# Regrouped prefetch of the first layer's remaining modulation weights, with a new spread of their products over attention and projection

A Trainium2 kernel in raw Bass, reviewed for correctness before it was run.

## The reference

~~~python
import math
import jax, jax.numpy as jnp
from jax import lax
import numpy as np
D_MODEL = 1024
BATCH = 1
SEQ = 256
DEPTH = 4
GRID_W = 64
CTX_LEN = 256
N_MIXERS = 3
N_A = (DEPTH + 2) // 3
N_B = (DEPTH + 1) // 3
N_C = DEPTH // 3
DA_HEADS = 8
DA_HEAD_DIM = D_MODEL // (2 * DA_HEADS)
Q_BLOCK = 128
RET_HEADS = 4
RET_QK_DIM = D_MODEL // RET_HEADS
RET_V_DIM = 2 * RET_QK_DIM
RET_CHUNK = 128
NA_HEADS = 16
NA_HEAD_DIM = D_MODEL // NA_HEADS
NA_KH = 8
NA_KW = 16
FFN_HIDDEN = -(-8 * D_MODEL // (3 * 256)) * 256
ROPE_BASE = 10000.0
EPS = 1e-6
F32 = jnp.float32
kernel_name = 'hybrid_diffattn_retention_natten_prefix_trunk'
def _rms(x):
    x32 = x.astype(F32)
    return x32 * lax.rsqrt(jnp.mean(x32 * x32, axis=-1, keepdims=True) + EPS)
def rms_norm(x, g):
    return (_rms(x) * g.astype(F32)).astype(x.dtype)
def modulate(x, g, shift, scale):
    return rms_norm(x, g) * (1 + scale) + shift
def ada_mod(cond, w, b):
    m = jax.nn.silu(cond) @ w + b
    return [a[:, None, :] for a in jnp.split(m, 6, axis=-1)]
def axial_rope(x, rows, cols):
    d = x.shape[-1]
    f = d // 4
    inv = ROPE_BASE ** (-jnp.arange(f, dtype=F32) / f)
    ang = jnp.concatenate([rows.astype(F32)[:, None] * inv, cols.astype(F32)[:, None] * inv], axis=-1)[:, None, :]
    cos, sin = jnp.cos(ang), jnp.sin(ang)
    x32 = x.astype(F32)
    x1, x2 = x32[..., : d // 2], x32[..., d // 2:]
    return jnp.concatenate([x1 * cos - x2 * sin, x1 * sin + x2 * cos], axis=-1).astype(x.dtype)
def swiglu(h, w_in, w_out):
    a, b = jnp.split(h @ w_in, 2, axis=-1)
    return (jax.nn.silu(a) * b) @ w_out
def _diff_core(q, k, v, lam, scale):
    s = jnp.einsum('bqnd,bknd->bnqk', q, k).astype(F32) * scale
    p = jax.nn.softmax(s, axis=-1)
    b, n, tq, tk = p.shape
    p = p.reshape(b, n // 2, 2, tq, tk)
    a = p[:, :, 0] - lam * p[:, :, 1]
    return jnp.einsum('bhqk,bkhe->bqhe', a.astype(v.dtype), v)
def diff_attention(hx, hz, w_qkv, w_o, lam_p, subln_g, lam_init, rows, cols, need_ctx):
    B, L, D = hx.shape
    H, dh = DA_HEADS, DA_HEAD_DIM
    def qkv(h):
        T = h.shape[1]
        q, k, v = jnp.split(h @ w_qkv, 3, axis=-1)
        return q.reshape(B, T, 2 * H, dh), k.reshape(B, T, 2 * H, dh), v.reshape(B, T, H, 2 * dh)
    qx, kx, vx = qkv(hx)
    qz, kz, vz = qkv(hz)
    qx = axial_rope(qx, rows, cols)
    kx = axial_rope(kx, rows, cols)
    lp = lam_p.astype(F32)
    lam = jnp.exp(jnp.sum(lp[0] * lp[1])) - jnp.exp(jnp.sum(lp[2] * lp[3])) + lam_init
    scale = dh ** -0.5
    k_all = jnp.concatenate([kx, kz], axis=1)
    v_all = jnp.concatenate([vx, vz], axis=1)
    nb = L // Q_BLOCK
    qb = jnp.moveaxis(qx.reshape(B, nb, Q_BLOCK, 2 * H, dh), 1, 0)
    ox = lax.map(lambda qi: _diff_core(qi, k_all, v_all, lam, scale), qb)
    ox = jnp.moveaxis(ox, 0, 1).reshape(B, L, H, 2 * dh)
    def finish(o):
        o = rms_norm(o, subln_g) * (1.0 - lam_init)
        return o.reshape(B, o.shape[1], H * 2 * dh) @ w_o
    out_x = finish(ox)
    out_z = finish(_diff_core(qz, kz, vz, lam, scale)) if need_ctx else None
    return out_x, out_z
def _retention_scan(q, k, v, log_g, S0, inclusive):
    B, T, H, dk = q.shape
    dv = v.shape[-1]
    C = RET_CHUNK
    n = T // C
    def chunks(a):
        return jnp.moveaxis(a.astype(F32).reshape(B, n, C, H, a.shape[-1]), 1, 0)
    idx = jnp.arange(C, dtype=F32)
    diff = idx[:, None] - idx[None, :]
    mask = (diff >= 0) if inclusive else (diff > 0)
    dmat = jnp.where(mask[None], jnp.exp(jnp.maximum(diff, 0.0)[None] * log_g[:, None, None]), 0.0)
    xi = jnp.exp((idx[:, None] + 1.0) * log_g[None, :])
    zeta = jnp.exp((C - 1.0 - idx)[:, None] * log_g[None, :])
    decay_c = jnp.exp(C * log_g)
    def step(S, inp):
        qc, kc, vc = inp
        s = jnp.einsum('bihd,bjhd->bhij', qc, kc) * dmat
        o = jnp.einsum('bhij,bjhe->bihe', s, vc) + jnp.einsum('bihd,bhde->bihe', qc, S) * xi[None, :, :, None]
        S = S * decay_c[None, :, None, None] + jnp.einsum('bjhd,bjhe->bhde', kc * zeta[None, :, :, None], vc)
        return S, o
    S, o = lax.scan(step, S0, (chunks(q), chunks(k), chunks(v)))
    return jnp.moveaxis(o, 0, 1).reshape(B, T, H, dv), S
def retention(hx, hz, w_in, w_o, decay_logit, rows, cols, need_ctx):
    B = hx.shape[0]
    H, dk, dv = RET_HEADS, RET_QK_DIM, RET_V_DIM
    def proj(h):
        T = h.shape[1]
        q, k, v, g = jnp.split(h @ w_in, [H * dk, 2 * H * dk, 2 * H * dk + H * dv], axis=-1)
        return q.reshape(B, T, H, dk), k.reshape(B, T, H, dk) * dk ** -0.5, v.reshape(B, T, H, dv), g
    qx, kx, vx, gx = proj(hx)
    qz, kz, vz, gz = proj(hz)
    qx = axial_rope(qx, rows, cols)
    kx = axial_rope(kx, rows, cols)
    log_g = jax.nn.log_sigmoid(decay_logit.astype(F32))
    S0 = jnp.zeros((B, H, dk, dv), F32)
    def flip(a):
        return a[:, ::-1]
    oz_f, Sz_f = _retention_scan(qz, kz, vz, log_g[0], S0, True)
    ox_f, _ = _retention_scan(qx, kx, vx, log_g[0], Sz_f, True)
    oz_b, Sz_b = _retention_scan(flip(qz), flip(kz), flip(vz), log_g[1], S0, False)
    ox_b, _ = _retention_scan(flip(qx), flip(kx), flip(vx), log_g[1], Sz_b, False)
    def finish(o, g):
        T = o.shape[1]
        o = _rms(o).reshape(B, T, H * dv).astype(g.dtype)
        return (jax.nn.silu(g) * o) @ w_o
    out_x = finish(ox_f + flip(ox_b), gx)
    out_z = finish(oz_f + flip(oz_b), gz) if need_ctx else None
    return out_x, out_z
def neighborhood_attention(hx, hz, w_qkv, w_o, rpb, need_ctx):
    B, L, D = hx.shape
    H, dh = NA_HEADS, NA_HEAD_DIM
    R = L // GRID_W
    W = GRID_W
    kh = min(NA_KH, R)
    kw = NA_KW
    scale = dh ** -0.5
    def qkv(h):
        T = h.shape[1]
        q, k, v = jnp.split(h @ w_qkv, 3, axis=-1)
        return q.reshape(B, T, H, dh), k.reshape(B, T, H, dh), v.reshape(B, T, H, dh)
    qx, kx, vx = qkv(hx)
    qz, kz, vz = qkv(hz)
    kg = kx.reshape(B, R, W, H, dh)
    vg = vx.reshape(B, R, W, H, dh)
    col = jnp.arange(W)
    cs = jnp.clip(col - kw // 2, 0, W - kw)
    col_ok = (col[None, :] >= cs[:, None]) & (col[None, :] < cs[:, None] + kw)
    dc_idx = jnp.clip(col[None, :] - col[:, None] + NA_KW - 1, 0, 2 * NA_KW - 2)
    rpb32 = rpb.astype(F32)
    def row_block(args):
        r, qr = args
        rs = jnp.clip(r - kh // 2, 0, R - kh)
        kb = lax.dynamic_slice_in_dim(kg, rs, kh, axis=1)
        vb = lax.dynamic_slice_in_dim(vg, rs, kh, axis=1)
        dr_idx = rs + jnp.arange(kh) - r + NA_KH - 1
        bias = rpb32[:, dr_idx[:, None, None], dc_idx[None, :, :]]
        bias = jnp.where(col_ok[None, None], bias, -jnp.inf).transpose(0, 2, 1, 3)
        s_lat = jnp.einsum('bqhd,bkwhd->bhqkw', qr, kb).astype(F32) * scale + bias
        s_ctx = jnp.einsum('bqhd,bnhd->bhqn', qr, kz).astype(F32) * scale
        s = jnp.concatenate([s_lat.reshape(B, H, W, kh * W), s_ctx], axis=-1)
        p = jax.nn.softmax(s, axis=-1).astype(vb.dtype)
        p_lat = p[..., : kh * W].reshape(B, H, W, kh, W)
        return (jnp.einsum('bhqkw,bkwhd->bqhd', p_lat, vb)
                + jnp.einsum('bhqn,bnhd->bqhd', p[..., kh * W:], vz))
    qg = jnp.moveaxis(qx.reshape(B, R, W, H, dh), 1, 0)
    ox = lax.map(row_block, (jnp.arange(R), qg))
    out_x = jnp.moveaxis(ox, 0, 1).reshape(B, L, D) @ w_o
    out_z = None
    if need_ctx:
        s = jnp.einsum('bqhd,bkhd->bhqk', qz, kz).astype(F32) * scale
        p = jax.nn.softmax(s, axis=-1).astype(vz.dtype)
        oz = jnp.einsum('bhqk,bkhd->bqhd', p, vz)
        out_z = oz.reshape(B, oz.shape[1], D) @ w_o
    return out_x, out_z
def setup_inputs(seed: int = 0) -> dict:
    key = jax.random.key(seed)
    ks = jax.random.split(key, 24)
    D = D_MODEL
    def nrm(k, shape, s):
        return jax.random.normal(k, shape, F32) * s
    gamma0 = 1.0 - 2.0 ** (-5.0 - jnp.arange(RET_HEADS, dtype=F32))
    decay_base = jnp.log(gamma0) - jnp.log1p(-gamma0)
    ret_in_w = 2 * RET_HEADS * RET_QK_DIM + 2 * RET_HEADS * RET_V_DIM
    return {
        'x': nrm(ks[0], (BATCH, SEQ, D), 1.0),
        'c': nrm(ks[1], (BATCH, D), 1.0),
        'ctx': nrm(ks[2], (BATCH, CTX_LEN, D), 1.0),
        'c_ctx': nrm(ks[3], (D,), 1.0),
        'w_ada': nrm(ks[4], (DEPTH, D, 6 * D), 0.5 * D ** -0.5),
        'b_ada': nrm(ks[5], (DEPTH, 6 * D), 0.02),
        'norm_g': 1.0 + nrm(ks[6], (DEPTH, 2, D), 0.02),
        'ffn_in': nrm(ks[7], (DEPTH, D, 2 * FFN_HIDDEN), D ** -0.5),
        'ffn_out': nrm(ks[8], (DEPTH, FFN_HIDDEN, D), FFN_HIDDEN ** -0.5),
        'final_g': 1.0 + nrm(ks[9], (D,), 0.02),
        'da_w_qkv': nrm(ks[10], (N_A, D, 3 * D), D ** -0.5),
        'da_w_o': nrm(ks[11], (N_A, D, D), D ** -0.5),
        'da_lambda': nrm(ks[12], (N_A, 4, DA_HEAD_DIM), 0.1),
        'da_subln': 1.0 + nrm(ks[13], (N_A, 2 * DA_HEAD_DIM), 0.02),
        'ret_w_in': nrm(ks[14], (N_B, D, ret_in_w), D ** -0.5),
        'ret_w_o': nrm(ks[15], (N_B, RET_HEADS * RET_V_DIM, D), (RET_HEADS * RET_V_DIM) ** -0.5),
        'ret_decay': decay_base[None, None, :] + nrm(ks[16], (N_B, 2, RET_HEADS), 0.1),
        'na_w_qkv': nrm(ks[17], (N_C, D, 3 * D), D ** -0.5),
        'na_w_o': nrm(ks[18], (N_C, D, D), D ** -0.5),
        'na_rpb': nrm(ks[19], (N_C, NA_HEADS, 2 * NA_KH - 1, 2 * NA_KW - 1), 0.02),
    }
def reference(x, c, ctx, c_ctx, w_ada, b_ada, norm_g, ffn_in, ffn_out, final_g,
              da_w_qkv, da_w_o, da_lambda, da_subln,
              ret_w_in, ret_w_o, ret_decay,
              na_w_qkv, na_w_o, na_rpb):
    B, L, D = x.shape
    t = jnp.arange(L)
    rows = t // GRID_W
    cols = t % GRID_W
    z = ctx
    cz = c_ctx[None, :]
    ia = ib = ic = 0
    for li in range(DEPTH):
        kind = li % N_MIXERS
        need_ctx = li < DEPTH - 1
        sh1, sc1, gt1, sh2, sc2, gt2 = ada_mod(c, w_ada[li], b_ada[li])
        zsh1, zsc1, zgt1, zsh2, zsc2, zgt2 = ada_mod(cz, w_ada[li], b_ada[li])
        hx = modulate(x, norm_g[li, 0], sh1, sc1)
        hz = modulate(z, norm_g[li, 0], zsh1, zsc1)
        if kind == 0:
            lam_init = 0.8 - 0.6 * math.exp(-0.3 * li)
            ox, oz = diff_attention(hx, hz, da_w_qkv[ia], da_w_o[ia], da_lambda[ia], da_subln[ia],
                                    lam_init, rows, cols, need_ctx)
            ia += 1
        elif kind == 1:
            ox, oz = retention(hx, hz, ret_w_in[ib], ret_w_o[ib], ret_decay[ib], rows, cols, need_ctx)
            ib += 1
        else:
            ox, oz = neighborhood_attention(hx, hz, na_w_qkv[ic], na_w_o[ic], na_rpb[ic], need_ctx)
            ic += 1
        x = x + gt1 * ox
        x = x + gt2 * swiglu(modulate(x, norm_g[li, 1], sh2, sc2), ffn_in[li], ffn_out[li])
        if need_ctx:
            z = z + zgt1 * oz
            z = z + zgt2 * swiglu(modulate(z, norm_g[li, 1], zsh2, zsc2), ffn_in[li], ffn_out[li])
    return rms_norm(x, final_g)
_drawn_inputs = setup_inputs
def setup_inputs(seed=0):
    import zlib
    import numpy as np
    out = dict(_drawn_inputs(seed))
    spreads = {}
    factors = {'norm_g': 3.697, 'final_g': 7.923, 'da_lambda': 4.369, 'da_subln': 7.722, 'na_rpb': 64.0}
    for name, (base, spread) in spreads.items():
        noise = np.random.default_rng([zlib.crc32(name.encode()), seed]).standard_normal(out[name].shape)
        drawn = base * np.exp(spread * noise) if base else spread * noise
        out[name] = __import__('jax').numpy.asarray(drawn.astype(out[name].dtype))
    for name, factor in factors.items():
        out[name] = (out[name] * factor).astype(out[name].dtype)
    return out
~~~

## The kernel before

This version passed the check below.

Parts that the change does not touch are left out, as marked.

~~~python
import math
from contextlib import ExitStack
import numpy as np
import concourse.bass as bass
from concourse import mybir
F32 = mybir.dt.float32
F32R = mybir.dt.float32r
F16 = mybir.dt.float16
ALU = mybir.AluOpType
ACT = mybir.ActivationFunctionType
AX = mybir.AxisListType
P = 128
D = 1024
KT = D // P
SEQ = 256
CTX = 256
TOK = SEQ + CTX
DEPTH = 4
GRID_W = 64
ROWS = SEQ // GRID_W
HIDDEN = -(-8 * D // (3 * 256)) * 256
JT = HIDDEN // P
DA_HEADS = 8
DA_DIM = D // (2 * DA_HEADS)
RET_HEADS = 4
RET_QK = D // RET_HEADS
RET_V = 2 * RET_QK
ET = RET_V // P
NA_HEADS = 16
NA_KH, NA_KW = 8, 16
NA_DIM = D // NA_HEADS
RPB_W = 2 * NA_KW - 1
RPB_PAD = 2 * GRID_W - 1
MOD = 6 * KT
EPS = 1e-6
X_PARTS = ((0, 4), (4, 6), (6, 8))
RING = 4
AHEAD = RING
ADA_RING = 2
ADA_FIRST = 2 * KT
ADA_PAIRS = (0, 1, 2, 3, 4, 4, 4, 4)
ADA_GROUPS = ((16, 0, (16, 17, 0, 1, 5, 2)), (22, 1, (6, 3)), (24, 0, (7, 20)), (26, 1, (21, 3)), (28, 0, (7, 20)),
              (30, 1, (21, 3)), (32, 0, (22, 20)), (34, 1, (21,)), (35, 0, (22, 23)), (37, 1, (20, 21)), (39, 0, (22,)))
ADA_MIXER = 40
ADA_VALUES = 3
ADA_TILE = ((0, 1, 1), (0, 0, 2), (1, 2, 1), (1, 2, 1), (1, 3, 1), (1, 3, 1), (1, 3, 1), (1, 3, 1))
ADA_TAIL = (1, 9)
ADA_PROJECT = (1, 1, 1, 0, 0, 0)
LOOPED = 4
ADA_TRIPS = ((10, 4), (1, 0))
RET_HIGHS, RET_LOWS = 13, 11
RET_SPLIT = (8, 9, 12, 10, 11, 13, 14, 15)
OUT_REST = (3, 0, 1, 2, 4, 5)
WIDE = SEQ + 2
OUT_AHEAD = 4
OUT_PARTS = ((0, 4), (4, 2), (6, 2))
HALVES = (slice(0, D // 2), slice(D // 2, D))
V_BANKS = ((0, 1, 2, 3), (6, 7, 4, 5))
LAST_O, LAST_MS = 4, 5
Q_AHEAD = 3
Q_BETWEEN = 2
COLS = (slice(0, SEQ), slice(SEQ, TOK))
MS_BANKS = ((3, 4), (7, 6))
KINDS = [li % 3 for li in range(DEPTH)]
MIXER_UNITS = {0: 4 * KT, 1: RET_HEADS * 12 + 2 * KT, 2: 4 * KT}
FFN_UNITS = 3 * JT
UNITS = sum(MIXER_UNITS[k] + FFN_UNITS for k in KINDS)
def shape_tables():
    t = np.arange(SEQ)
    rows, cols = (t // GRID_W).astype(np.float32), (t % GRID_W).astype(np.float32)
    def angles(f):
        inv = (np.float32(10000.0) ** (-np.arange(f, dtype=np.float32) / np.float32(f))).astype(np.float32)
        return np.concatenate([inv[:, None] * rows, inv[:, None] * cols], 0).astype(np.float32)
    a = angles(DA_DIM // 4)
    half = DA_DIM // 2
    ang = np.stack([a[p % half] for p in range(P)])
    sign = np.array([1.0 if p % DA_DIM < half else -1.0 for p in range(P)], np.float32)[:, None]
    c, s = np.cos(ang), np.sin(ang) * sign
    q = np.float32(DA_DIM ** -0.5)
    da_rope = np.stack([c * q, s * q, c, s], 1).astype(np.float32)
    b = angles(RET_QK // 4)
    ret_rope = np.stack([np.cos(b), np.sin(b)], 1).astype(np.float32)
    key = (np.arange(2)[None, :, None] * P + np.arange(P)[:, None, None])
    qry = np.arange(SEQ)[None, None, :]
    ret_exp = np.stack([np.maximum(qry - key, 0), np.maximum(key - qry, 0),
                        CTX + qry - key, CTX - qry + key], 1).astype(np.float16)
    col = np.arange(GRID_W)
    cs = np.clip(col - NA_KW // 2, 0, GRID_W - NA_KW)
    ok = (col[None, :] >= cs[:, None]) & (col[None, :] < cs[:, None] + NA_KW)
    mask = np.where(ok, 0.0, -3.0e38).astype(np.float32)
    return {"da_rope": da_rope, "ret_rope": ret_rope, "ret_exp": ret_exp,
            "na_mask": np.concatenate([mask, mask], 0), "ident": np.eye(P, dtype=np.float32)}
class Links:
    def __init__(self, eng, sem):
        self.eng, self.sem, self.base, self.n = eng, sem, 0, 0
    def __call__(self, ins):
        self.n += 1
        ins.then_inc(self.sem, 1)
        self.eng.wait_ge(self.sem, self.base + self.n)
    def loop(self, trips, per):
        return _LinkedLoop(self, trips, per)
class _LinkedLoop:
    def __init__(self, links, trips, per):
        self.links, self.trips, self.per = links, trips, per
        self.start = links.n
        self.loop = links.eng.Fori(0, trips)
    def __enter__(self):
        i = self.loop.__enter__()
        self.links.base, self.links.n = i * self.per + self.start, 0
        return i
    def __exit__(self, *error):
        if error[0] is None:
            assert self.links.n == self.per, self.links.n
        self.links.base, self.links.n = 0, self.start + self.trips * self.per
        return self.loop.__exit__(*error)
class Layer:
    def __init__(self, sem, li, first_unit):
        self.li, self.kind, self.par = li, KINDS[li], li % 2
        self.n, self.nf = first_unit, first_unit + MIXER_UNITS[self.kind]
        self.zq = li < DEPTH - 1
        self.W = TOK if self.zq else SEQ
        self.na = self.kind == 2
        self.da = sum(k == 0 for k in KINDS[:li])
        self.banks = 6 if self.zq else 4
        self.groups = (3 if self.zq else 2) * (2 if self.na else 1)
        self.first = (5 if self.kind != 1 else 6) if self.zq else KT
        if self.zq:
            self.half_done = sem(f"half_done_{li}")
        self.v_done = sem(f"v_done_{li}")
        self.s_done = sem(f"s_done_{li}")
        if self.kind != 2:
            self.osq_ready = sem(f"osq_ready_{li}")
            self.oms_done = sem(f"oms_done_{li}")
            self.ors_ready = sem(f"ors_ready_{li}")
        self.y_ready = sem(f"y_ready_{li}")
        self.y_hi_ready = sem(f"y_hi_ready_{li}")
        self.y_lo_ready = sem(f"y_lo_ready_{li}")
        if self.kind == 1:
            self.darg_ready = sem(f"darg_ready_{li}")
            self.dexp_ready = sem(f"dexp_ready_{li}")
            self.rot_ready = sem(f"rot_ready_{li}")
            self.high_ready = sem(f"high_ready_{li}")
            self.low_ready = sem(f"low_ready_{li}")
            self.sT_ready = sem(f"sT_ready_{li}")
            self.o_done = sem(f"o_done_{li}")
            self.silu_g = sem(f"silu_g_{li}")
            self.osum_step = sem(f"osum_step_{li}")
        else:
            self.v_act = sem(f"v_act_{li}")
            self.v_dve = sem(f"v_dve_{li}")
            self.qk_dve = sem(f"qk_dve_{li}")
            self.qk_act = sem(f"qk_act_{li}")
            self.negmax = sem(f"negmax_{li}")
            self.e_ready = sem(f"e_ready_{li}")
            self.a_ready = sem(f"a_ready_{li}")
            self.t_done = sem(f"t_done_{li}")
            self.aT_ready = sem(f"aT_ready_{li}")
            self.vst_ready = sem(f"vst_ready_{li}")
            self.pv_done = sem(f"pv_done_{li}")
        if not self.zq:
            self.scaled_ready = sem(f"scaled_ready_{li}")
        self.silu_ready = sem(f"silu_ready_{li}")
        self.u_free = sem(f"u_free_{li}")
        self.u_hi_ready = sem(f"u_hi_ready_{li}")
        self.u_lo_ready = sem(f"u_lo_ready_{li}")
        self.out_done = sem(f"out_done_{li}")
def ada_start(li):
    return ADA_MIXER if li == 0 else MOD * (li + 1)
def ada_last(li):
    return MOD * (li + 2) - ada_start(li) - sum(trips * per for trips, per in ADA_TRIPS)
def first_unit_of(c):
    return c // 2 + 4 * (c % 2) if c < KT else c
def out_bank(L, m):
    return ((7, 6) if L.zq else (6, 7))[m] if m < 2 else OUT_REST[m - 2]
def turned_bank(g, sub):
    return (1, 4, 5)[g] if sub else g
def da_banks(L):
    return (3, 7) if L.zq else (LAST_O, LAST_MS)
def score_order(L):
    return (0, 1, 2, 4, 5, 3) if L.zq and not L.na else tuple(range(L.banks))
def trunk(nc, xT_in, cond_in, weights, ada_w, ada_b, gains, final_g, lam_in, subln_in, decay_in,
          rpb_in, da_rope_in, ret_rope_in, ret_exp_in, na_mask_in, ident_in, out, layers=DEPTH):
    with ExitStack() as ctx:
        def sb(name, shape, dt=F32, at=ctx):
            return at.enter_context(nc.sbuf_tensor(name, shape, dt))
        def sem(name):
            return ctx.enter_context(nc.semaphore(name))
        mod = sb("mod", [P, 2, MOD, 2])
        amp = sb("amp", [P, 2, 2, KT, 2])
        ada_sum = sb("ada_sum", [P, LOOPED, 2])
        bias_ada = sb("bias_ada", [P, DEPTH, MOD])
        gain = sb("gain", [P, DEPTH, 2, KT])
        gain_f = sb("gain_f", [P, KT])
        eps_c = sb("eps_c", [P, 1])
        one_c = sb("one_c", [P, 1])
        ones = sb("ones", [P, P])
        ident = sb("ident", [P, P])
        lam_sum = sb("lam_sum", [P, 2, 2])
        neg_lam = sb("neg_lam", [P, 2])
        subln = sb("subln", [P, 2])
        logit = sb("logit", [P, 2 * RET_HEADS])
        log_g = sb("log_g", [P, 2, RET_HEADS])
        lg_cur = sb("lg_cur", [P, 2])
# ... lines 204 to 268 left out
                rq_hi = sb("rq_hi", [P, 4, TOK], F32R, s2)
                rq_lo = sb("rq_lo", [P, 4, TOK], F32R, s2)
                rv_hi = sb("rv_hi", [P, 4, RET_V], F32R, s2)
                rv_lo = sb("rv_lo", [P, 4, RET_V], F32R, s2)
            ry_lo = sb("ry_lo", [P, RET_HEADS * ET, TOK], F32R, s)
            ry_hi = sb("ry_hi", [P, RET_HEADS * ET, TOK], F32R, s)
            sT_lo = sb("sT_lo", [P, 3, TOK], F32R, s)
            sT_hi = sb("sT_hi", [P, 3, TOK], F32R, s)
            sb("before_tables", [P, 2, TOK], F32, s)
            ret_rope = sb("ret_rope", [P, 2, SEQ], F32, s)
            ret_exp = sb("ret_exp", [P, 4, 2, SEQ], F16, s)
            decay = sb("decay", [P, 2, 2, SEQ], F32, s)
            darg = sb("darg", [P, 2, SEQ], F32, s)
        rpb_skew = nc.dram_tensor("rpb_skew", (NA_HEADS * 7, GRID_W, RPB_PAD), F32, kind="Internal").ap()
        low_banks = ctx.enter_context(nc.psum_tensor("low_banks", [P, 4, TOK], F32))
        high_banks = ctx.enter_context(nc.psum_tensor("high_banks", [P, 4, TOK], F32))
        bank = [low_banks[:, b, :] for b in range(4)] + [high_banks[:, b, :] for b in range(4)]
        def raw_part(L, m):
            return bank[out_bank(L, m)][:, 0:SEQ]
        cond_p = high_banks[:, :, :].rearrange("p (c a) n -> p c (a n)", c=2)
        cond_row = ada_rest[0:1, 4:6, :]
        cond_wide = [low_banks[:, 0:2, :], high_banks[:, 1:3, :]]
        raw_loaded = [sem(f"raw_loaded{r}") for r in range(RING)]
        small_in, table_in = sem("small_in"), sem("table_in")
        x_loaded = [sem(f"x_loaded{i}") for i in range(3)]
        hi_ready, lo_ready, unit_used = sem("hi_ready"), sem("lo_ready"), sem("unit_used")
        ada_loaded = [sem(f"ada_loaded{r}") for r in range(ADA_RING)]
        pair_loaded = [sem(f"pair_loaded{g}") for g in range(5)]
        shift_loaded = sem("shift_loaded")
        cond_loaded, cond_spread = sem("cond_loaded"), sem("cond_spread")
        ratio_ready, second_scaled = sem("ratio_ready"), sem("second_scaled")
        rest_loaded = [sem(f"rest_loaded{g}") for g in range(2)]
        ada_done, mod_ready, cond_ready, consts = sem("ada_done"), sem("mod_ready"), sem("cond_ready"), sem("consts")
        dve_own, act_own = sem("dve_own"), sem("act_own")
        small_parts, small_exps = sem("small_parts"), sem("small_exps")
        x_new, sq_ready = (sem("x_new"), sem("z_new")), (sem("x_sq_ready"), sem("z_sq_ready"))
        ssum_step = (sem("x_ssum_step"), sem("z_ssum_step"))
        ms_done, rstd_ready = (sem("x_ms_done"), sem("z_ms_done")), (sem("x_rstd_ready"), sem("z_rstd_ready"))
        norm_t, h_hi_ready = (sem("x_norm_t"), sem("z_norm_t")), (sem("x_h_hi_ready"), sem("z_h_hi_ready"))
        h_ready = (sem("x_h_ready"), sem("z_h_ready"))
        h_full_ready, h_full_used = (sem("x_h_full_ready"), sem("z_h_full_ready")), sem("h_full_used")
        fin_ready, stored = sem("fin_ready"), sem("stored")
        skew_in, skew_out = sem("skew_in"), sem("skew_out")
        bias_in = [sem("bias_in0"), sem("bias_in1")]
        plan = []
        first_unit = 0
        for li in range(layers):
            plan.append(Layer(sem, li, first_unit))
            first_unit += MIXER_UNITS[KINDS[li]] + FFN_UNITS
        UN = first_unit
        SMALL = 16 * 5
        NORMS = 2 * layers
        apart = [0]
        for L in plan:
            apart += [KT - L.first, 4 if L.zq else 0]
        def z_tiles(q):
            return sum(apart[:q])
        mod_flat = mod[:, :, :, :].rearrange("p l a c -> p (l a) c")
        bias_flat = bias_ada[:, :, :].rearrange("p l a -> p (l a)")
        lam_sb = ada_rest[:, 6, 0:8 * DA_DIM].rearrange("p (l a d) -> p l a d", l=2, a=4)
        lam_pr = ada_rest[:, 6, 8 * DA_DIM:12 * DA_DIM].rearrange("p (l a d) -> p l a d", l=2, a=2)
        square_room = {2: rope_room[:, 0, :], 3: rope_room[:, 1, :], 4: tmp[:, 0, :], 5: tmp[:, 1, :], 6: rstd[:, :], 7: lnm[:, :]}
        h_full = ada_rest[:, 7, :].rearrange("p (r n) -> p r n", r=2)
        def ada_slot(i):
            if i < 20:
                return (ada_first[:, i, :] if i < 12 else ada_rest[:, i - 12, :]).rearrange("p (a n) -> p a n", a=4)
            return v_all[:, :, 2 * P * (i - 20):2 * P * (i - 20) + 2 * P]
        def quarters(t):
            return t.rearrange("p (a n) -> p a n", a=4)
        block = ctx.enter_context(nc.Block())
        def gate_buf(e):
            return lnm[:, :] if e % 2 == 0 else darg[:, :, :].rearrange("p a n -> p (a n)")
        @block.sync
        def _(sp):
            def loads(c, i=0, stride=0):
                if c >= UN:
                    return
                r = c % RING
                if c >= KT + RING:
                    sp.wait_ge(lo_ready, i * (2 * stride) + 2 * (c - RING + 1))
                elif c >= RING:
                    sp.wait_ge(unit_used, c - RING + 1)
                sp.dma_start(w_raw[:, r, :], weights[bass.ds(i * stride + first_unit_of(c), 1)]
                             .rearrange("a p n -> (a p) n")).then_inc(raw_loaded[r], 16)
            def load_range(c, end):
                end = min(end, UN)
                while (end - c) % RING:
                    loads(c)
                    c += 1
                if end > c:
                    with sp.Fori(0, (end - c) // RING) as i:
                        for j in range(RING):
                            loads(c + j, i, RING)
            def ada_chunk(a, slot):
                return sp.dma_start(ada_slot(slot), quarters(ada_w[a:a + 1].rearrange("a p n -> (a p) n")))
            def ada_pair(m):
                for j in range(2):
                    ada_chunk(j * KT + m, 2 * m + j).then_inc(pair_loaded[ADA_PAIRS[m]], 16)
            def ada_rest_load(g):
                a, s, slots = ADA_GROUPS[g]
                for j, slot in enumerate(slots):
                    ada_chunk(a + j, slot).then_inc(rest_loaded[s], 16)
            def ada_load(li, r, i, per):
                sp.wait_ge(ada_done, i * per + (r + ada_start(li) - 1))
                sp.dma_start(ada_raw[:, r % 2, :], ada_w[bass.ds(i * per + (r + ada_start(li)), 1)]
                             .rearrange("a p n -> (a p) n")).then_inc(ada_loaded[r % 2], 16)
            sp.dma_start(cond_row, cond_in.unsqueeze(0)).then_inc(cond_loaded, 16)
            for i, (a, b) in enumerate(X_PARTS):
                if i == 2:
                    ada_chunk(0, 0).then_inc(shift_loaded, 16)
                    sp.dma_start(bias_ada[:, :, :], ada_b).then_inc(pair_loaded[0], 16)
                    sp.dma_start(gain[:, :, :, :], gains).then_inc(pair_loaded[0], 16)
                    ada_chunk(KT, 1).then_inc(pair_loaded[0], 16)
                sp.dma_start(xT[:, a:b, :], xT_in[:, a:b, :]).then_inc(x_loaded[i], 16)
            loads(1)
            loads(0)
            ada_pair(1)
            ada_pair(2)
            sp.dma_start(lam_sb[:, :, :, :], lam_in.partition_broadcast(P)).then_inc(small_in, 16)
            sp.dma_start(logit[:, :], decay_in.partition_broadcast(P)).then_inc(small_in, 16)
            for dst, src in ((subln, subln_in), (ident, ident_in), (gain_f, final_g)):
                sp.dma_start(dst[:, :], src).then_inc(small_in, 16)
            loads(2)
            loads(3)
            for m in range(3, KT):
                ada_pair(m)
            loads(4)
            loads(5)
            sp.wait_ge(ada_done, 6)
            ada_rest_load(0)
            loads(6)
            loads(7)
            sp.wait_ge(ada_done, 8)
            ada_rest_load(1)
            for c in range(KT, KT + RING):
                loads(c)
            at = KT + RING
            load_range(at, 22)
            sp.wait_ge(plan[0].vst_ready, 2)
            sp.wait_ge(ada_done, 22)
            ada_rest_load(2)
            load_range(22, 24)
            sp.wait_ge(plan[0].vst_ready, 4)
            sp.wait_ge(ada_done, 24)
            ada_rest_load(3)
            sp.wait_ge(ada_done, 26)
            ada_rest_load(4)
            load_range(24, 26)
            sp.wait_ge(ada_done, 28)
            ada_rest_load(5)
            load_range(26, 28)
            sp.wait_ge(plan[0].vst_ready, 6)
            sp.wait_ge(ada_done, 30)
            ada_rest_load(6)
            load_range(28, 30)
            sp.wait_ge(ada_done, 32)
            ada_rest_load(7)
            load_range(30, plan[0].nf)
            at = plan[0].nf
            sp.wait_ge(plan[0].vst_ready, KT)
            sp.wait_ge(ada_done, 34)
            ada_rest_load(8)
            sp.wait_ge(ada_done, 35)
            ada_rest_load(9)
            sp.wait_ge(ada_done, 37)
            ada_rest_load(10)
            def bias_load(L, t, slot, reused):
                row = GRID_W * RPB_PAD
                if reused:
                    sp.wait_ge(L.negmax, t * L.banks - L.banks)
                for sub in range(2):
                    for qr in range(ROWS):
                        src = bass.AP(tensor=rpb_skew.tensor, offset=(ROWS - 1 - qr) * row + GRID_W - 1,
                                      ap=[[7 * row, NA_HEADS], [RPB_PAD - 1, GRID_W], [row, ROWS], [1, GRID_W]])
                        lo = GRID_W * (qr % 2)
                        dst = bias[lo:lo + GRID_W, slot, sub, qr // 2, :].rearrange("p (r k) -> p r k", k=GRID_W)
                        sp.dma_start(dst, src[bass.ds(t * 2 + sub, 1)].rearrange("a c r k -> (a c) r k"))\
                          .then_inc(bias_in[slot], 16)
            for L in plan:
                if L.na:
                    load_range(at, L.n + KT + RING)
                    at = L.n + KT + RING
                    for t in range(2):
                        bias_load(L, t, t, False)
                        loads(at)
                        loads(at + 1)
                        at += 2
                    with sp.Fori(0, (KT - 2) // 2) as i:
                        for s in range(2):
                            bias_load(L, i * 2 + (2 + s), s, True)
                            loads(at + 2 * s, i, 4)
                            loads(at + 2 * s + 1, i, 4)
                    at += 2 * (KT - 2)
                if L.li + 1 < layers:
                    load_range(at, L.nf + RING)
                    sp.wait_ge(rstd_ready[0], 2 * L.li + 2)
                    if L.li == 0:
                        sp.wait_ge(skew_out, 16)
                        sp.wait_ge(ada_done, ADA_MIXER)
                    sp.dma_start(cond_l[:, :, :], cond_in.partition_broadcast(P)).then_inc(cond_loaded, 16)
                    at, r = L.nf + RING, 0
                    for trips, per in ADA_TRIPS:
                        with sp.Fori(0, trips) as i:
                            for j in range(RING):
                                loads(at + j, i, RING)
                                for k in range(j * per // RING, (j + 1) * per // RING):
                                    ada_load(L.li, r + k, i, per)
                        at += trips * RING
                        r += trips * per
                    per = ada_last(L.li) // 8
                    for k in range(8):
                        loads(at)
                        for j in range(per):
                            ada_load(L.li, r + k * per + j, 0, 0)
                        at += 1
            load_range(at, UN)
            for i, (m, count) in enumerate(OUT_PARTS):
                sp.wait_ge(fin_ready, i + 1)
                sp.dma_start(out[:, m:m + count, :], xT[:, m:m + count, 0:SEQ if layers == DEPTH else TOK])\
                    .then_inc(stored, 16)
            sp.wait_ge(stored, 16 * len(OUT_PARTS))
        @block.gpsimd
        def _(pool):
            nc.gpsimd.memset(ones[:, :], 1.0).then_inc(consts, 1)
            nc.gpsimd.memset(eps_c[:, :], EPS).then_inc(consts, 1)
            nc.gpsimd.memset(one_c[:, :], 1.0).then_inc(consts, 1)
            pool.sem_inc(lo_ready, 2 * KT)
            with pool.Fori(0, (UN - KT) // RING) as i:
                for r in range(RING):
                    for j, part in enumerate(HALVES):
                        pool.wait_ge(hi_ready, i * (2 * RING) + (2 * KT + 2 * r + j + 1))
                        nc.gpsimd.tensor_tensor(out=w_lo[:, r, part], in0=w_raw[:, r, part], in1=w_hi[:, r, part],
                                                op=ALU.subtract).then_inc(lo_ready, 1)
        @block.tensor
        def _(pe):
            def mm(dst, lhsT, rhs, start, stop, **kw):
                return nc.tensor.matmul(dst, lhsT, rhs, start=start, stop=stop, **kw)
            def three(dst, stat, mov, start, stop, **kw):
                mm(dst, stat[0], mov[0], start, False, **kw)
                mm(dst, stat[0], mov[1], False, False, **kw)
                return mm(dst, stat[1], mov[0], False, stop, **kw)
            def weight(slot, a, b):
                r = slot % RING
                return w_hi[:, r, a:b], w_lo[:, r, a:b]
            def first(n):
                pe.wait_ge(lo_ready, n * 2 + 1)
            def take(n):
                pe.wait_ge(lo_ready, n * 2 + 2)
            def unit(n, slot, dst, src, W, k0=0, start=True, stop=True, tiles=range(KT), at=0):
                if tiles[0] < KT // 2:
                    first(n)
                for k in tiles:
                    if k == max(KT // 2, tiles[0]):
                        take(n)
                    last = three(dst[:, at:W], weight(slot, k * P, k * P + P),
                                 (src[0][:, k0 + k, at:W], src[1][:, k0 + k, at:W]),
                                 start and k == 0, stop and k == KT - 1)
                return last
            H = (h_hi, h_lo)
            def last_square_sum(q):
                pe.wait_ge(ssum_step[0], KT * (q + 1) - 1)
                b = bank[MS_BANKS[q % 2][0]][:, COLS[0]]
                mm(b, ones[:, :], ssum[:, COLS[0]], True, False)
                pe.wait_ge(sq_ready[0], KT * (q + 1))
                mm(b, ones[:, :], tmp[:, 1, COLS[0]], False, True).then_inc(ms_done[0], 1)
                pe.sem_inc(ssum_step[0], 1)
            def rows(slot, banks, c, tiles, q=None):
                for k in tiles:
                    if q is not None:
                        pe.wait_ge(h_ready[c], q * KT + k + 1)
                    for g, b in enumerate(banks):
                        last = three(b[:, COLS[c]], weight(slot + g, k * P, k * P + P),
                                     (h_hi[:, k, COLS[c]], h_lo[:, k, COLS[c]]), k == 0, k == KT - 1)
                return last
            def opening_unscaled(n, q):
                front, rear = range(KT // 2), range(KT // 2, KT)
                def by_high(slot, banks):
                    for k in front:
                        pe.wait_ge(h_ready[0], q * KT + k + 1)
                        for g, b in enumerate(banks):
                            hi = weight(slot + g, k * P, k * P + P)[0]
                            mm(b[:, 0:WIDE], hi, h_hi[:, k, 0:WIDE], k == 0, False)
                            mm(b[:, 0:WIDE], hi, h_lo[:, k, 0:WIDE], False, False)
                def by_low(slot, banks):
                    for k in front:
                        for g, b in enumerate(banks):
                            mm(b[:, 0:WIDE], weight(slot + g, k * P, k * P + P)[1], h_hi[:, k, 0:WIDE], False, False)
                def whole(slot, banks):
                    for k in rear:
                        pe.wait_ge(h_ready[0], q * KT + k + 1)
                        for g, b in enumerate(banks):
                            last = three(b[:, 0:WIDE], weight(slot + g, k * P, k * P + P),
                                         (h_hi[:, k, 0:WIDE], h_lo[:, k, 0:WIDE]), False, k == KT - 1)
                    last.then_inc(unit_used, 2)
                for u in (0, 2):
                    banks = bank[u:u + 2]
                    pe.wait_ge(hi_ready, (n + u + 1) * 2 + 2)
                    by_high(n + u, banks)
                    if u == 0:
                        last_square_sum(q)
                    first(n + u + 1)
                    by_low(n + u, banks)
                    take(n + u + 1)
                    whole(n + u, banks)
            def opening(n, q):
                front, rear = range(KT // 2), range(KT // 2, KT)
                first(n + 1)
                rows(n, bank[0:2], 0, front, q)
                first(n + 3)
                if q % 2 and z_tiles(q + 1) > z_tiles(q) + 2:
                    pe.wait_ge(x_new[1], z_tiles(q + 1) - 2)
                rows(n + 2, bank[2:4], 0, front)
                rows(n, bank[0:2], 0, rear, q)
                square_sum(q, 1)
                take(n + 3)
                rows(n + 2, bank[2:4], 0, rear)
                rows(n, bank[0:2], 1, range(KT), q).then_inc(unit_used, 2)
                rows(n + 2, bank[2:4], 1, range(KT)).then_inc(unit_used, 2)
            def square_sum(q, c):
                pe.wait_ge(ssum_step[0], KT * (q + 1))
                if c and z_tiles(q + 1):
# ... lines 590 to 796 left out
            def project(L, q, last_turn, last_weighted, last_mean_square):
# ... lines 798 to 834 left out
                else:
                    pe.wait_ge(L.y_ready, RET_HEADS * ET + 2)
                    n = L.n + 12 * RET_HEADS
                    R = (ry_hi, ry_lo)
# ... lines 839 to 914 left out
            def ffn(L, q):
# ... lines 916 to 935 left out
                for half in range(2):
                    banks = bank[4 * half:4 * half + 4]
                    if half and ada:
                        pe.wait_ge(ada_done, MOD * (li + 2))
                    def step(n_at, slot, k_at, begin, signal):
                        first(n_at)
# ... lines 942 to 1010 left out
        def _(act):
# ... lines 1012 to 1149 left out
            def attention(L):
# ... lines 1151 to 1220 left out
                def tile_da(t, c, i, place):
                    if place:
                        if L.li == 0 and place == 1:
                            act.wait_ge(ada_done, 18)
                        exps(t - 1, range(1 if place >= 2 else 0, L.banks))
                        value_rows(t - 1)
# ... lines 1227 to 1460 left out
        def _(dve):
            own = Links(dve, dve_own)
            V = nc.vector
# ... lines 1464 to 1470 left out
            def ada_product(r, w, cond, dump):
                for c in range(2):
                    last = V.scalar_tensor_tensor(out=dump, in0=w, scalar=1.0, in1=cond[:, c, :], op0=ALU.mult,
                                                  op1=ALU.mult, accum_out=ada_sum[:, r, c:c + 1])
                    if c == 0:
                        own(last)
                last.then_inc(ada_done, 1)
            def ada_sums(at, a, count):
                own(V.tensor_tensor(out=mod_flat[:, bass.ds(at, count), :], in0=ada_sum[:, 0:count, :],
                                    in1=bias_flat[:, bass.ds(a, count)].unsqueeze(2).to_broadcast([P, count, 2]),
                                    op=ALU.add))
            def opening_pair():
                for c in range(2):
                    dve.wait_ge(cond_ready, c + 1)
                    for j in range(2):
# ... lines 1486 to 1495 left out
                        else:
                            last.then_inc(ada_done, 1)
                            dve.wait_ge(ada_done, j + 1)
                modulated(0)
            def first_pair(m, between):
                for j in range(2):
                    if j == 0:
                        dve.wait_ge(pair_loaded[ADA_PAIRS[m]], 32 * ADA_PAIRS.count(ADA_PAIRS[m]))
                    for c in range(2):
# ... lines 1505 to 1507 left out
                        if c == 0:
                            own(last)
                            if j == 0:
                                between()
                    last.then_inc(ada_done, 1)
                    dve.wait_ge(ada_done, 2 * m + j + 1)
                modulated(m)
            def modulated(m):
# ... lines 1516 to 1521 left out
            def last_pair(c, between):
# ... lines 1523 to 1525 left out
                for j in range(2):
# ... lines 1527 to 1531 left out
                    else:
                        last.then_inc(ada_done, 1)
                        dve.wait_ge(ada_done, 2 * m + j + 1)
                    if j == 0:
                        between()
# ... lines 1537 to 1542 left out
            def rest_products(count):
                for p in range(turn[0], turn[0] + count):
# ... lines 1545 to 1556 left out
                    else:
                        last.then_inc(ada_done, 1)
                        dve.wait_ge(ada_done, a + 1)
                        if row == LOOPED - 1:
                            ada_sums(a - row, a - row, LOOPED)
# ... lines 1562 to 1567 left out
            def modulation(la):
                dve.wait_ge(ada_done, MOD * (la + 1))
                amplitudes(la, 0)
                amplitudes(la, 1).then_inc(mod_ready, 1)
# ... lines 1572 to 1777 left out
            def attention(L, e0):
# ... lines 1779 to 1876 left out
                if L.li == 0:
                    V.memset(rpb_rows[:, :], 0.0).then_inc(small_parts, 1)
                    for t in range(KT):
                        tile_da(t, min(t, 1), ADA_TILE[t])
                else:
                    tile_da(0, 0)
# ... lines 1883 to 1886 left out
                if L.li == 0:
                    rest_products(ADA_TAIL[0])
                weights_(KT - 1)
                if L.li == 0:
                    rest_products(ADA_TAIL[1])
                subnorm(KT - 1, LAST_O)
                low(KT - 1, LAST_O)
            def project(L, q):
                e0 = KT * q
                if L.kind != 1:
                    n = L.n + 3 * KT
                    if L.li == 0:
                        rest_products(ADA_PROJECT[0])
                    if not L.zq:
                        dve.wait_ge(norm_t[1], q * KT + 1)
# ... lines 1902 to 1913 left out
                    for m in range(L.first):
                        dve.wait_ge(unit_used, n + m + 1)
                        residual(L, 2, bank[out_bank(L, m)], m, L.W)
                        if L.li == 0:
                            if m:
                                add_square(e0 + m, (m - 1) % 2, L.W)
                            rest_products(ADA_PROJECT[m + 1])
                        elif m < KT - 1:
                            add_square(e0 + m + 1, m % 2, L.W)
# ... lines 1923 to 2027 left out
            def ffn(L, e0):
# ... lines 2029 to 2034 left out
                def ada_units(i, r0, per, first, count):
                    for k in range(first, first + count):
                        r = r0 + k
                        dve.wait_ge(ada_loaded[r % 2], i * (8 * per) + 16 * ((ada_start(li) - ADA_MIXER + r) // 2 + 1))
                        ada_product(k - first, ada_raw[:, r % 2, :], cond_p, dump)
                        dve.wait_ge(ada_done, i * per + (r + 1 + ada_start(li)))
                    ada_sums(i * per + (at + r0 + first), i * per + (ada_start(li) + r0 + first), count)
                def hidden(i, j0, r0, per):
# ... lines 2043 to 2188 left out
def kernel(layers=DEPTH, **inputs):
# ... lines 2190 to 2208 left out
    args = [nc.dram_tensor(k, v.shape, mybir.dt.from_np(v.dtype), kind="ExternalInput").ap()
            for k, v in arrays.items()]
    W = SEQ if layers == DEPTH else TOK
    out = nc.dram_tensor("out_x", (P, KT, W), F32, kind="ExternalOutput").ap()
# ... lines 2213 to 2217 left out
~~~

## The change

Layer 0 streams modulation chunks 16 to 39 into borrowed slots while attention runs, and the vector engine multiplies them in the gaps. The change splits the last chunks into single-chunk groups. It starts each load as soon as its own slot is free, so that up to three chunks are on the way before the attention tail needs them. The products are moved a little later, out of the middle tiles and into the tail and the projection, so that the vector engine waits less for weights.

~~~diff
--- before.py
+++ after.py
@@ -39,14 +39,15 @@
 ADA_RING = 2
 ADA_FIRST = 2 * KT
 ADA_PAIRS = (0, 1, 2, 3, 4, 4, 4, 4)
 ADA_GROUPS = ((16, 0, (16, 17, 0, 1, 5, 2)), (22, 1, (6, 3)), (24, 0, (7, 20)), (26, 1, (21, 3)), (28, 0, (7, 20)),
-              (30, 1, (21, 3)), (32, 0, (22, 20)), (34, 1, (21,)), (35, 0, (22, 23)), (37, 1, (20, 21)), (39, 0, (22,)))
+              (30, 1, (21, 3)), (32, 0, (22, 20)), (34, 1, (21,)), (35, 0, (23,)), (36, 1, (22,)), (37, 0, (20,)),
+              (38, 1, (21,)), (39, 0, (23,)))
 ADA_MIXER = 40
 ADA_VALUES = 3
-ADA_TILE = ((0, 1, 1), (0, 0, 2), (1, 2, 1), (1, 2, 1), (1, 3, 1), (1, 3, 1), (1, 3, 1), (1, 3, 1))
-ADA_TAIL = (1, 9)
-ADA_PROJECT = (1, 1, 1, 0, 0, 0)
+ADA_TILE = ((0, 1, 1), (0, 0, 2), (1, 3, 0), (1, 3, 0), (1, 3, 0), (1, 3, 0), (1, 3, 1), (1, 3, 1))
+ADA_TAIL = (1, 10)
+ADA_PROJECT = (1, 1, 1, 1, 0, 0)
 LOOPED = 4
 ADA_TRIPS = ((10, 4), (1, 0))
 RET_HIGHS, RET_LOWS = 13, 11
 RET_SPLIT = (8, 9, 12, 10, 11, 13, 14, 15)
@@ -420,19 +421,22 @@
             sp.wait_ge(plan[0].vst_ready, 6)
             sp.wait_ge(ada_done, 30)
             ada_rest_load(6)
             load_range(28, 30)
-            sp.wait_ge(ada_done, 32)
+            sp.wait_ge(ada_done, 31)
             ada_rest_load(7)
             load_range(30, plan[0].nf)
             at = plan[0].nf
             sp.wait_ge(plan[0].vst_ready, KT)
+            ada_rest_load(8)
+            sp.wait_ge(ada_done, 33)
+            ada_rest_load(9)
             sp.wait_ge(ada_done, 34)
-            ada_rest_load(8)
+            ada_rest_load(10)
             sp.wait_ge(ada_done, 35)
-            ada_rest_load(9)
-            sp.wait_ge(ada_done, 37)
-            ada_rest_load(10)
+            ada_rest_load(11)
+            sp.wait_ge(ada_done, 36)
+            ada_rest_load(12)
             def bias_load(L, t, slot, reused):
                 row = GRID_W * RPB_PAD
                 if reused:
                     sp.wait_ge(L.negmax, t * L.banks - L.banks)
~~~

## The check

The check is the build for the chip, then a run in the instruction-level simulator with its race detector on. The run must end, and the outputs must be finite and agree with the reference within bounds. The ways it can end:

A. it passes
B. a data race: two accesses to the same memory (SBUF, PSUM or DRAM) that nothing orders, a PSUM bank conflict among them
C. a semaphore race: a wait that different increments can meet, or an increment or clear that is not ordered with a wait and can change what the wait sees
D. deadlock or hang: instructions wait on each other for ever, whether the build finds the cycle, the simulator stops, or the run times out
E. NaN or inf turns up in an output or on the way
F. wrong values: finite, but they differ from the reference by more than the check allows
G. a read of memory that was never written or still holds another tile's data, or an access out of bounds
H. the build refuses the kernel: no space, an operand or instruction that the hardware rules do not allow, or a check of the builder such as low-precision accumulation
I. the chip stops the program with an error

## The review, before the run

**Product counts.** Chunks 16 to 39 need 48 products, two per chunk.
- Before: 3 (`ADA_VALUES`) + 32 (tiles) + 10 (tail) + 3 (projection) = 48.
- After: 3 + 30 + 11 + 4 = 48.
- The running count after tiles 0 to 7 is 5, 7, 11, 15, 19, 23, 28, 33. It is 34 and 44 after the tail, and 48 at `m == 2` of the projection.
- `ADA_PROJECT` still has six entries for `m + 1 <= 5`.
- Chunk 17 still finishes in tile 0, so `act.wait_ge(ada_done, 18)` keeps its place.

**Slot reuse.** Every new load waits for the last reader of its slot.
- Chunk 34 goes to slot 21, last read as chunk 30, behind `ada_done` 31.
- Chunk 35 goes to slot 23, fresh, behind `vst_ready` KT.
- Chunk 36 goes to slot 22 (chunk 32), behind 33.
- Chunk 37 goes to slot 20 (chunk 33), behind 34.
- Chunk 38 goes to slot 21 (chunk 34), behind 35.
- Chunk 39 goes to slot 23 (chunk 35), behind 36.

The bytes are therefore safe against early overwriting.

**Deadlock.** Each `ada_done` threshold is reached by products whose groups were issued earlier in the sync engine's order. For example, 31 needs chunk 30 from group 5, and 36 needs chunk 35 from group 8. The old tail already depended on the sync engine passing `load_range(30, plan[0].nf)` and `vst_ready` KT. No new cycle appears.

**Completion semaphores: the place of least trust.** There are still only two: `rest_loaded = [sem(f"rest_loaded{g}") for g in range(2)]`. The wait inside `rest_products` is left out. Multi-chunk groups share a semaphore, so it must wait for the running total at each group's first chunk.

In the old code, a load on one semaphore was issued only after `ada_done` showed the previous group on that semaphore consumed. Group 8 followed 34 (chunk 33 of group 6). Group 9 followed 35 (chunk 34 of group 7). Group 10 followed 37 (chunk 36 of group 8). At most one unconsumed group was ever in flight per semaphore.

The new tail keeps three groups in flight on two semaphores.
- `rest_loaded[1]`: groups 1, 3 and 5 bring it to 96. Group 7 (chunk 34) adds 16, so its wait is for 112.
- Group 9 (chunk 36), also on semaphore 1, is issued after `sp.wait_ge(ada_done, 33)`, which only says chunk 32 is finished.
- The vector engine reaches the wait for 112 at product 36, after `ada_done` 34. Nothing holds group 9 until that wait has passed or group 7 has landed.
- A mixture of increments from both transfers can lift 96 to 112 while chunk 34 is still partly unwritten.

The pattern repeats.
- Group 10 (semaphore 0, behind 34) overtakes the wait for group 8 (208), which comes after `ada_done` 35.
- Group 11 (behind 35) overtakes the wait for group 9.
- Group 12 (behind 36) overtakes the wait for group 10.
- Group 8 itself has only `ada_done` 31 and `vst_ready` KT before it. Group 6's wait for 192 comes at product 32, after `ada_done` 32. Whether `vst_ready` covers that lies in omitted lines, but the group 9 case does not depend on it.

Issuing from one queue does not rescue this. The Trainium skill's page "DMA: Bandwidth & Descriptors" says that a transfer's completion increments come from separate engines finishing independently. It also says that two transfers in flight on one semaphore can satisfy a wait early, and asks for one semaphore per in-flight slot. Group 7 will usually have landed in time, so values may well come out right. The ordering is still missing, and the detector should report the ambiguous wait. It could instead be reported as chunk 34's write against its read.

**Group 7's wait lowered to 31.** This is safe on its own. Group 5's wait was passed at chunk 30, before `ada_done` 31.

**Numerics, shapes and build.** Products, operands and formulas are the same, and slot views are already in use. No new allocation or instruction form appears.

Chances: A 6, B 6, C 82, D 2, E 1, F 1, G 1, H 0.5, I 0.5.

Forecast: C

## The result

The version failed with a semaphore race.

~~~text
SemaphoreRace: DVE (I-13007) waits for semaphore $125 rest_loaded1 >= 112, which can be met by SP (I-199) (incremented it to 112) and also by SP (I-207) (incremented it to 128): on hardware the wait may pass after either.
~~~

## The repair

A later version passed the same check. Against the failing version:

~~~diff
--- before.py
+++ after.py
@@ -34,20 +34,19 @@
 MOD = 6 * KT
 EPS = 1e-6
 X_PARTS = ((0, 4), (4, 6), (6, 8))
 RING = 4
 AHEAD = RING
 ADA_RING = 2
 ADA_FIRST = 2 * KT
 ADA_PAIRS = (0, 1, 2, 3, 4, 4, 4, 4)
 ADA_GROUPS = ((16, 0, (16, 17, 0, 1, 5, 2)), (22, 1, (6, 3)), (24, 0, (7, 20)), (26, 1, (21, 3)), (28, 0, (7, 20)),
-              (30, 1, (21, 3)), (32, 0, (22, 20)), (34, 1, (21,)), (35, 0, (23,)), (36, 1, (22,)), (37, 0, (20,)),
-              (38, 1, (21,)), (39, 0, (23,)))
+              (30, 1, (21, 3)), (32, 0, (22, 20)), (34, 1, (21,)), (35, 0, (22, 23)), (37, 1, (20, 21)), (39, 0, (22,)))
 ADA_MIXER = 40
 ADA_VALUES = 3
 ADA_TILE = ((0, 1, 1), (0, 0, 2), (1, 3, 0), (1, 3, 0), (1, 3, 0), (1, 3, 0), (1, 3, 1), (1, 3, 1))
 ADA_TAIL = (1, 10)
 ADA_PROJECT = (1, 1, 1, 1, 0, 0)
 LOOPED = 4
 ADA_TRIPS = ((10, 4), (1, 0))
 RET_HIGHS, RET_LOWS = 13, 11
 RET_SPLIT = (8, 9, 12, 10, 11, 13, 14, 15)
@@ -416,32 +415,29 @@
             ada_rest_load(4)
             load_range(24, 26)
             sp.wait_ge(ada_done, 28)
             ada_rest_load(5)
             load_range(26, 28)
             sp.wait_ge(plan[0].vst_ready, 6)
             sp.wait_ge(ada_done, 30)
             ada_rest_load(6)
             load_range(28, 30)
-            sp.wait_ge(ada_done, 31)
+            sp.wait_ge(ada_done, 32)
             ada_rest_load(7)
             load_range(30, plan[0].nf)
             at = plan[0].nf
             sp.wait_ge(plan[0].vst_ready, KT)
+            sp.wait_ge(ada_done, 34)
             ada_rest_load(8)
-            sp.wait_ge(ada_done, 33)
+            sp.wait_ge(ada_done, 35)
             ada_rest_load(9)
-            sp.wait_ge(ada_done, 34)
+            sp.wait_ge(ada_done, 37)
             ada_rest_load(10)
-            sp.wait_ge(ada_done, 35)
-            ada_rest_load(11)
-            sp.wait_ge(ada_done, 36)
-            ada_rest_load(12)
             def bias_load(L, t, slot, reused):
                 row = GRID_W * RPB_PAD
                 if reused:
                     sp.wait_ge(L.negmax, t * L.banks - L.banks)
                 for sub in range(2):
                     for qr in range(ROWS):
                         src = bass.AP(tensor=rpb_skew.tensor, offset=(ROWS - 1 - qr) * row + GRID_W - 1,
                                       ap=[[7 * row, NA_HEADS], [RPB_PAD - 1, GRID_W], [row, ROWS], [1, GRID_W]])
                         lo = GRID_W * (qr % 2)
~~~

## Which parts matter

Each of these was run through the same check:

- only the part of the repair at lines 43 to 44 (from `(30, 1, (21, 3)), (32, 0, (22, 20)), (34, 1, (21,)), (35, 0, (23,)), (`) of the failing version: was refused by the build ("IndexError: tuple index out of range /   line 2216, in kernel: trunk(nc, *args, out, layers=layers) /   line 341, in trunk: @block.sync")
- only the part of the repair at lines 425 to 425 (from `sp.wait_ge(ada_done, 31)`) of the failing version: failed with a semaphore race, as before
- only the part of the repair at lines 430 to 438 (from `ada_rest_load(8)`) of the failing version: deadlocked ("DeadlockException: Deadlock detected! / simulate(): machine quiescent with 43 timeline(s) still parked — deadlock: /   core 0 I-10170: parked on SemWait { wait: SyncWait { sync_type: semaphore, id: 134, ant_name: Some("x_new"), wait_mode: sem_ge_imm, wait_value: Some(9), wait_reg: None }, receive_overhead_ns: 8 }")
- the repair without its part at lines 43 to 44 (from `(30, 1, (21, 3)), (32, 0, (22, 20)), (34, 1, (21,)), (35, 0, (23,)), (`) of the failing version: deadlocked ("DeadlockException: Deadlock detected! / simulate(): machine quiescent with 43 timeline(s) still parked — deadlock: /   core 0 I-10170: parked on SemWait { wait: SyncWait { sync_type: semaphore, id: 134, ant_name: Some("x_new"), wait_mode: sem_ge_imm, wait_value: Some(9), wait_reg: None }, receive_overhead_ns: 8 }")
- the repair without its part at lines 425 to 425 (from `sp.wait_ge(ada_done, 31)`) of the failing version: passed the check
- the repair without its part at lines 430 to 438 (from `ada_rest_load(8)`) of the failing version: was refused by the build ("IndexError: tuple index out of range /   line 2216, in kernel: trunk(nc, *args, out, layers=layers) /   line 341, in trunk: @block.sync")

## Why

**The fault.** Modulation chunks 16 to 39 have two completion semaphores, `rest_loaded = [sem(f"rest_loaded{g}") for g in range(2)]`. In `ada_rest_load`, every chunk adds 16 to its group's semaphore. On semaphore 1, groups 1, 3 and 5 hold two chunks each and bring the count to 96. Group 7, `(34, 1, (21,))`, brings it to 112. Group 9, `(36, 1, (22,))`, brings it to 128.

Those are the numbers in the message: the wait is `>= 112`, one load raised the count to 112 and the other to 128.

**What failed to order them.** `ada_done` shows that the vector engine has passed the wait for chunk 34 once chunk 34 is finished, which is `ada_done` 35. The changed code issues group 9 behind `sp.wait_ge(ada_done, 33)`, which shows only that chunk 32 is finished. When group 9 starts, group 7 may still be landing and the wait for 112 may still lie ahead. A mixture of sixteen increments from both loads can lift 96 to 112.

By the same arithmetic, groups 10, 11 and 12 are early too. They need 36, 37 and 38, but wait for 34, 35 and 36. The tool stopped at one wait, so these are worked out, not reported.

Group 8 is issued with no `ada_done` wait of its own. Whether `vst_ready` orders it after the wait of group 6 is not settled.

**What the repair does.** It restores the table with eleven groups and the tail with thresholds 34, 35 and 37.
- Group 9 behind 35: chunk 34 is finished, so the wait for 112 has been passed.
- Group 8 behind 34: chunk 33 is finished, so group 6's wait at chunk 32 has been passed.
- Group 10 behind 37: chunk 36 is finished, so group 8's wait at chunk 35 has been passed.

At each issue, the previous group on that semaphore has been waited for, so only the loads of one group can meet each wait. This is a cure, paid for with less prefetch.

**What the part runs decide.** The table and the issue list belong together.
- The table alone, or the repair without the list, gives `IndexError: tuple index out of range`. The sync engine still calls `ada_rest_load(11)` and `ada_rest_load(12)`, and the table ends at 10.
- The list alone, or the repair without the table, deadlocks. With thirteen groups, the sync engine's calls end at `ada_rest_load(10)`, which loads chunk 37. Nothing loads chunks 38 and 39. After 44 products (`ADA_VALUES`, tiles and tail), the next one, `rest_products(ADA_PROJECT[0])`, needs chunk 38 and stands before the first `residual`. The vector engine waits for a load that no engine issues, and later waiters park behind it. The printed `x_new` wait for 9 fits this, but its engine is not shown and its increment is in omitted lines.
- Changing only 31 back to 32 leaves the race as before, and the repair with 31 kept passes. That line has nothing to do with the fault.

The new `ADA_TILE`, `ADA_TAIL` and `ADA_PROJECT` stay in the passing version, so the spread of products is not at fault either.

**Other repairs, not run.** The single-chunk groups could be kept with `ada_done` thresholds 33, 35, 36, 37 and 38 for groups 8 to 12. To keep the failing thresholds from group 9 on, with group 8 behind 33, groups 7 to 10 could each have a semaphore of their own, four in all. Group 11 could then reuse group 7's behind 35, and group 12 group 8's behind 36. With three, group 10 would share with group 7 behind only 34.

## On a chip

It can do harm: the wait can pass while slot 21 still holds part of chunk 30 in place of chunk 34, which would give wrong modulation values with no error. The Trainium skill's page "DMA: Bandwidth & Descriptors" says that two transfers in flight on one semaphore can satisfy a wait early, and reports stale reads seen that way on trn2. How often it would strike here is not shown; group 7 is issued before `load_range(30, plan[0].nf)` and group 9 after it.

## The review in hindsight

The review chose the right letter and the exact wait. The deciding step was to give the semaphore real numbers ("Group 7 (chunk 34) adds 16, so its wait is for 112") and to set the place of that wait, after `ada_done` 34, against group 9's gate of 33. Comparing with the old gates, 34, 35 and 37, showed which property the change gave up. It also kept slot safety apart from semaphore safety: by its count every slot was free in time, and the race was still there.

Its verdict that lowering 32 to 31 is safe was confirmed by the run of the repair that kept 31.

One count is too low. "The new tail keeps three groups in flight on two semaphores" should be four groups not yet waited for. When the gate for group 10 opens at `ada_done` 34, chunks 34, 35, 36 and 37 can all be issued and unconsumed. This does not touch the forecast, but a repair built on the lower figure, with three semaphores in turn, would still let group 10 meet group 7's wait.

## What to carry to other kernels

When a change issues loads earlier, check two separate things for each load: that its buffer is free, and that the previous load, or group of loads under one wait, on the same semaphore has landed or the consumer has already passed its wait. A gate that proves the first may not prove the second. Write down each semaphore's running total and the progress count at which each wait has surely been passed, and compare it with the gate of the next load on it. A table of groups and the list of calls that issues them must change together: a call too many broke the build here, and a load too few left the kernel deadlocked.
